# A change to a kernel

A Trainium2 kernel in Tile for eight cores. Each change is traced through the code before it is run; then its result is given, and at the end why.

## The inputs

From the reference program:

~~~python
D_MODEL = 1024
BATCH = 1
SEQ = 2048
DEPTH = 1
PLE_DIM = 256
RWKV_HEAD_DIM = 64
RWKV_WIDTH = D_MODEL // 2
RWKV_HEADS = RWKV_WIDTH // RWKV_HEAD_DIM
DECAY_LORA = 64
AAA_LORA = 64
GATE_LORA = 128
POOL_WINDOWS = (2, 4, 8, 16)
POOL_GROUPS = len(POOL_WINDOWS)
POOL_WIDTH = D_MODEL // 2
POOL_GROUP_DIM = POOL_WIDTH // POOL_GROUPS
N_BRANCHES = 2
D_FF = 4 * D_MODEL
RMS_EPS = 1e-6
GN_EPS = 64e-5
L2_EPS = 1e-12
RWKV_COLS = 3 * RWKV_WIDTH + DECAY_LORA + AAA_LORA + GATE_LORA
GATE_COLS = N_BRANCHES * D_MODEL
D_IN = RWKV_COLS + POOL_WIDTH + GATE_COLS
kernel_name = "hybrid_rwkv7_multipool_gated"
_first_inputs = setup_float32
~~~

The reference program's inputs, by name, type and shape, before any split over the cores:

~~~text
x: bfloat16 [1, 2048, 1024]
p: bfloat16 [1, 1, 2048, 256]
g_mix: bfloat16 [1, 1024]
w_in: bfloat16 [1, 1024, 4352]
mu_shift: bfloat16 [1, 1792]
w0: bfloat16 [1, 512]
w_decay_up: bfloat16 [1, 64, 512]
a0: bfloat16 [1, 512]
w_aaa_up: bfloat16 [1, 64, 512]
w_gate_up: bfloat16 [1, 128, 512]
k_k: bfloat16 [1, 512]
k_a: bfloat16 [1, 512]
r_k: bfloat16 [1, 8, 64]
ln_x_w: bfloat16 [1, 512]
ln_x_b: bfloat16 [1, 512]
pool_w: bfloat16 [1, 4, 128, 128]
pool_scale: bfloat16 [1, 512]
b_gates: bfloat16 [1, 2048]
w_out_a: bfloat16 [1, 512, 1024]
w_out_b: bfloat16 [1, 512, 1024]
w_o: bfloat16 [1, 1024, 1024]
g_mlp: bfloat16 [1, 1024]
w_ff1: bfloat16 [1, 1024, 4096]
w_ff2: bfloat16 [1, 4096, 1024]
g_ple: bfloat16 [1, 1024]
w_ple_gate: bfloat16 [1, 1024, 1024]
w_ple_proj: bfloat16 [1, 256, 1024]
g_final: bfloat16 [1024]
~~~

## The kernel

This version passes the check below. Parts that the changes do not touch are left out, as marked.

~~~python
import math
from concourse import mybir
import concourse.bass as bass
import concourse.replica_groups as rg
F32 = mybir.dt.float32
BF = mybir.dt.bfloat16
H16 = mybir.dt.float16
U16 = mybir.dt.uint16
I32 = mybir.dt.int32
ALU = mybir.AluOpType
ACT = mybir.ActivationFunctionType
MUL, ADD, SUB, MAX = ALU.mult, ALU.add, ALU.subtract, ALU.max
T = 256
HALO = 16
D = 1024
NW = 11
CDEC = 0.5 * math.exp(-0.5)
def input_shard_spec():
    return {"p": (None, None, ("core_a", "core_b", "hbm"), None)}
def kernel(tc, ins, outs):
    nc = tc.nc
    out = outs[0]
    V, S, G_, PE = nc.vector, nc.scalar, nc.gpsimd, nc.tensor
# ... lines 24 to 26 left out
    with es:
# ... lines 28 to 30 left out
        cp = es.enter_context(tc.tile_pool(name="cp", bufs=1))
        def mmps(shape, dt=F32, tag="mm", bufs=3):
            return ps.tile(shape, dt, name="ps_" + tag, tag=tag, bufs=bufs)
        def scps(shape, dt=F32):
            return mmps(shape, dt, tag="sc", bufs=5)
        def chunk(ap2d, k0, nk, c0, ncol):
            t = wp.tile([128, nk, ncol], BF, name="w", tag="w")
            src = ap2d[k0 * 128:(k0 + nk) * 128, c0:c0 + ncol].rearrange("(k p) c -> p k c", p=128)
            nc.sync.dma_start(out=t[:], in_=src)
            return t
        x2d = ins["x"][0]
        x_own = cp.tile([128, 2, D], BF, name="x_own")
        x_halo = cp.tile([HALO, D], BF, name="x_halo")
        AQ, GQ = nc.scalar, nc.gpsimd
        tabl = cp.tile([128, 2], F32, name="tabl")
        V.memset(tabl[:], 0.0)
        S.activation(out=tabl[:, 0:1], in_=tabl[:, 1:2], func=ACT.Exp)
        mg_ = cp.tile([128, 8, T], BF, name="merged")
        warm = mg_[:, 0:2, :].rearrange("p a t -> p (a t)")
# ... lines 50 to 56 stand in the diff
        trf = cp.tile([128, 129], F32, name="trf")
        V.memset(trf[:], 1.0)
        G_.affine_select(out=idf[:], in_=idf[:], pattern=[[-1, 128]], compare_op=ALU.is_equal, fill=0.0, base=0, channel_multiplier=1)
        wps = mmps([128, 512])
        for q in range(14):
            PE.matmul(wps[:], lhsT=warm[:, 0:128], rhs=warm, start=True, stop=True)
# ... lines 63 to 79 stand in the diff
        wl = cp.tile([128, 512], BF, name="wl")
        wd = cp.tile([128, 512], BF, name="wd")
        wg = cp.tile([128, 512], BF, name="wg")
        V.memset(wd[64:128, :], 0.0)
        def param_rows(gi_, grp):
            prow = cp.tile([48, 128], BF, name=f"prow{gi_}")
            V.memset(prow[:], 0.0)
            off = 0
            for name, n, q in grp:
                src = ins[name][0]
                if name == "r_k":
                    src = src.rearrange("h n -> (h n)")
                q.dma_start(out=prow[off:off + n, :], in_=src.rearrange("(j p) -> j p", p=128))
                rows[name] = off + 48 * gi_
# ... lines 94 to 105 stand in the diff
        V.tensor_copy(ident[:], idf[:])
        id16 = cp.tile([128, 128], H16, name="id16")
        V.tensor_copy(id16[:], idf[:])
        cmat = cp.tile([128, 128], BF, name="cmat")
        bones = cp.tile([128, 128], BF, name="bones")
        V.memset(bones[:], 0.0)
        V.memset(bones[0:64, 0:64], 1.0)
        V.memset(bones[64:128, 64:128], 1.0)
        V.scalar_tensor_tensor(out=cmat[:], in0=bones[:], scalar=-1.0 / 64, in1=ident[:], op0=MUL, op1=ADD)
        bsel = cp.tile([128, 2], BF, name="bsel")
# ... lines 116 to 122 left out
        def rsqrt(v, pool, nm):
            shp = list(v.shape)
            y = pool.tile(shp, F32, name="rsy_" + nm, tag="rsy_" + nm, bufs=2)
            hv = pool.tile(shp, F32, name="rsh_" + nm, tag="rsh_" + nm, bufs=2)
            t = pool.tile(shp, F32, name="rst_" + nm, tag="rst_" + nm, bufs=2)
            V.tensor_scalar(out=y[:].bitcast(I32), in0=v.bitcast(I32), scalar1=-0.5, scalar2=1597463007.0, op0=MUL, op1=ADD)
            V.tensor_scalar(out=hv[:], in0=v, scalar1=-0.5, scalar2=None, op0=MUL)
            for it in range(2):
                V.tensor_tensor(out=t[:], in0=y[:], in1=hv[:], op=MUL)
                V.tensor_tensor(out=t[:], in0=t[:], in1=y[:], op=MUL)
                V.scalar_tensor_tensor(out=(v if it == 1 else y[:]), in0=t[:], scalar=1.5, in1=y[:], op0=ADD, op1=MUL)
# ... lines 134 to 141 stand in the diff
            PE.transpose(pp_[:], prows[gi_][:], ident[0:48, 0:48])
            V.tensor_copy(pvs[gi_][:], pp_[:])
        def parn(name, j, n):
            o = rows[name]
            return pvs[o // 48][:, o % 48 + j:o % 48 + j + n]
        def par(name, j):
            return parn(name, j, 1)
        def derived(name, n, s1, s2=None):
            t = cp.tile([128, n], F32, name="dv_" + name)
            if s2 is None:
                V.tensor_scalar(out=t[:], in0=parn(name, 0, n), scalar1=s1, scalar2=None, op0=MUL)
            else:
# ... lines 154 to 165 stand in the diff
        fp = es3.enter_context(tc.tile_pool(name="fp", bufs=1))
        thg = fp.tile([128, 16, T], H16, name="thg")
        m2 = fp.tile([128, 8, T], BF, name="m2")
        hT = fp.tile([128, 8, HALO + T], H16, name="hT")
        otT = fp.tile([128, 4, T], BF, name="otT")
        es2 = contextlib.ExitStack()
        es2.__enter__()
        bp = es2.enter_context(tc.tile_pool(name="poolb", bufs=1))
        rp = es2.enter_context(tc.tile_pool(name="rp", bufs=1))
        vv = rp.tile([128, 4, T], H16, name="vv")
# ... lines 176 to 182 stand in the diff
        rz = rp.tile([128, 4, T], H16, name="rz")
        k2 = rp.tile([128, 4, T], H16, name="k2")
        EI = rp.tile([128, 8, 128], F32, name="EI")
        xg = rp.tile([128, T], H16, name="xg")
        XR = rp.tile([128, 8, 768], H16, name="XR")
        TT = rp.tile([128, 16, 128], H16, name="TT")
        VT = rp.tile([128, 8, 2, 64], H16, name="VT")
        WU = rp.tile([128, 16, 128], H16, name="WU")
        BD = rp.tile([128, 2, 4, 128], H16, name="BD")
        BDT = rp.tile([128, 2, 4, 128], H16, name="BDT")
        PSI = rp.tile([128, 2, 4, 64], H16, name="PSI")
        XP = rp.tile([128, 4, 192], H16, name="XP")
        with tc.tile_pool(name="prepa", bufs=1) as pp:
            h = pp.tile([128, 2, D], H16, name="h")
            hh = pp.tile([HALO, D], H16, name="hh")
            junk = pp.tile([128, D], BF, name="junk")
            ss = pp.tile([128, 3], F32, name="ss")
            V.memset(ss[:], 1.0)
            junk2 = pp.tile([128, D], BF, name="junk2")
            S.activation(out=junk[:], in_=x_own[:, 0, :], func=ACT.Square, accum_out=ss[:, 0:1])
            V.scalar_tensor_tensor(out=junk2[:], in0=x_own[:, 1, :], scalar=1.0, in1=x_own[:, 1, :], op0=MUL, op1=MUL, accum_out=ss[:, 1:2])
            S.activation(out=junk[0:HALO, :], in_=x_halo[:], func=ACT.Square, accum_out=ss[0:HALO, 2:3])
            for c0, c1 in ((0, 2), (2, 3)):
                V.tensor_scalar(out=ss[:, c0:c1], in0=ss[:, c0:c1], scalar1=1.0 / D, scalar2=1e-6, op0=MUL, op1=ADD)
                G_.tensor_tensor(out=ss[:, c0:c1], in0=ss[:, c0:c1], in1=nh3[:, c0:c1], op=ALU.pow)
            hs = pp.tile([HALO, 1], F32, name="hs")
# ... lines 209 to 215 stand in the diff
                    PE.transpose(tp[:, HALO + i * 128:HALO + (i + 1) * 128], h[:, i, k * 128:(k + 1) * 128], id16[:])
                PE.transpose(tp[:, 0:HALO], hh[:, k * 128:(k + 1) * 128], id16[0:HALO, 0:HALO])
                if k % 2 == 0:
                    S.activation(out=hT[:, k, :], in_=tp[:], func=ACT.Copy, scale=par("g_mix", k))
                else:
                    V.tensor_scalar(out=hT[:, k, :], in0=tp[:], scalar1=par("g_mix", k), scalar2=None, op0=MUL)
        def zmm(w, half, n0, n):
            z = mmps([128, n])
            for k in range(8):
                PE.matmul(z[:], lhsT=w[:, k, half * 128:(half + 1) * 128], rhs=hT[:, k, n0:n0 + n], start=(k == 0), stop=(k == 7))
            return z
        def shifted(w, half, ct, dst):
            z = zmm(w, half, HALO - 1, T + 1)
# ... lines 229 to 269 stand in the diff
            shifted(w_lora, 0, 12, lw[:])
            S.activation(out=lwd[0:64, :], in_=lw[0:64, :], func=ACT.Tanh)
            dth = pp.tile([128, 2, 512], H16, name="dth")
            for c in range(2):
# ... lines 274 to 322 stand in the diff
        ctab = cp.tile([128, 8, 4, 16], F32, name="ctab")
        for gi, win in enumerate((2, 4, 8, 16)):
            V.memset(ctab[:, :, gi, :], 1.0 / win)
            V.tensor_scalar(out=ctab[:, 0, gi, :], in0=cnt[:], scalar1=1.0 / win, scalar2=None, op0=MAX)
        param_rows(1, (("b_gates", 16, GQ), ("pool_scale", 4, GQ), ("ln_x_w", 4, GQ), ("ln_x_b", 4, GQ), ("g_mlp", 8, GQ), ("g_ple", 8, GQ)))
# ... lines 328 to 379 stand in the diff
                return t[:, us, :].rearrange("p u (m x) -> p u m x", x=2 * b)
            def step1(li, hf):
                b = LEV[li]
                nb = 64 // b
                P1 = P1F[li]
                p1 = scps([128, 8, nb, b])
                for g in range(2):
                    us = slice(hf * 8 + g * 4, hf * 8 + g * 4 + 4)
                    for i in range(4):
                        u = hf * 8 + g * 4 + i
                        PE.matmul(p1[:, g * 4 + i, :, :], lhsT=GM[:, u, 0, :], rhs=lr(TM[:, u, :], b)[:, :, 0:b], start=True, stop=True)
                    V.copy_predicated(lr4(P1, us, b)[:, :, :, 0:b], mlev[:, 2 + li, :].rearrange("p (m i) -> p m i", i=b).unsqueeze(1).to_broadcast([128, 4, nb, b]), p1[:, g * 4:g * 4 + 4])
            def step2(li, g4):
# ... lines 393 to 395 left out
                us = slice(g4 * 4, g4 * 4 + 4)
                t2 = scps([128, 2, 4, nb, b])
                for i in range(4):
                    u = g4 * 4 + i
                    if li < 5:
                        PE.matmul(t2[:, 0, i, :, :], lhsT=TT[:, u, :], rhs=lr(P1[:, u, :], b)[:, :, 0:b], start=True, stop=True)
                    PE.matmul(t2[:, 1, i, :, :], lhsT=P1[:, u, :], rhs=lr(TT[:, u, :], b)[:, :, b:2 * b], start=True, stop=True)
                if li < 5:
                    if g4 % 2 == 0:
                        V.tensor_copy(lr4(TM, us, b)[:, :, :, 0:b], t2[:, 0])
                    else:
                        S.activation(out=lr4(TM, us, b)[:, :, :, 0:b], in_=t2[:, 0], func=ACT.Copy)
                S.activation(out=lr4(TT, us, b)[:, :, :, b:2 * b], in_=t2[:, 1], func=ACT.Copy)
            step1(0, 0)
# ... lines 410 to 416 stand in the diff
                    if li < 5:
                        step1(li + 1, hf)
            for g4 in range(4):
# ... lines 420 to 429 stand in the diff
                    cj = c * 4 + j
# ... lines 431 to 440 stand in the diff
                    V.tensor_tensor(out=BD[hs_, c, :, hs_], in0=f[hs_, :, 0:64], in1=el[hs_].to_broadcast([64, 4, 64]), op=MUL)
                V.tensor_tensor(out=PSI[:, c, :, :], in0=f[:, :, 64:128], in1=el.to_broadcast([128, 4, 64]), op=MUL)
                bt = scps([128, 4, 128], H16)
                for j in range(4):
                    PE.transpose(bt[:, j, :], BD[:, c, j, :], id16[:])
                S.activation(out=BDT[:, c, :, :], in_=bt[:], func=ACT.Copy)
            ft = scps([128, 4, 128])
            for j in range(4):
                PE.matmul(ft[:, j, :], lhsT=BD[:, 0, j, :], rhs=BDT[:, 1, j, :], start=True, stop=True)
# ... lines 450 to 454 left out
        with tc.tile_pool(name="post", bufs=1, reuse_waits="tile") as qp:
            with tc.collective(replica_groups=[list(range(8))], shared_outs=[XR[:]], sems=1) as cc:
                (recv,) = cc.sems
                inc = cc.remote_dma_broadcast_einops(XR[:], XP[:].rearrange("p j f -> p (j f)"), remote_sem=recv, repeat="R p f -> S p R f")
                cc.wait_inc(recv, inc, acquire=[XR[:]])
            if True:
# ... lines 461 to 484 left out
                for ch in range(4, 8):
                    w = chunk(w_in, 0, 8, 2304 + 256 * ch, 256)
                    for i in range(2):
                        z = zmm(w, i, HALO, T)
                        S.activation(out=thg[:, 2 * ch + i, :], in_=z[:], func=ACT.Tanh, scale=0.5, bias=hbg[:, 2 * ch + i:2 * ch + i + 1])
            for hf in range(2):
                w = chunk(w_in, 0, 8, 256 * hf, 256)
                for i in range(2):
                    shifted(w, i, 2 * hf + i, rz[:, 2 * hf + i, :])
# ... lines 494 to 511 stand in the diff
                        for j in range(0, 4, 2):
                            g = scps([128, 2, 2, 128])
                            for i in range(2):
                                rhs = AR[hs_, j + i, c, 1, :]
# ... lines 516 to 522 stand in the diff
                    q = scps([128, 4, 128])
                    yl = scps([128, 4, 128])
                    for j in range(4):
                        cj = c * 4 + j
                        for h_ in range(2):
                            hs_ = slice(h_ * 64, (h_ + 1) * 64)
                            u = unit(h_, c, j)
                            PE.matmul(q[hs_, j, :], lhsT=WU[:, u, 0:64], rhs=GM[:, u, 1, :], start=True, stop=True)
                            PE.matmul(yl[hs_, j, :], lhsT=WU[:, u, 64:128], rhs=GM[:, u, 1, :], start=True, stop=False)
# ... lines 532 to 557 left out
            for h_ in range(2):
                hs_ = slice(h_ * 64, (h_ + 1) * 64)
                V.tensor_copy(BDS[hs_, 0, :, hs_], s0[hs_, :, :])
                V.tensor_tensor(out=BDS[hs_, 1, :, hs_], in0=sm[hs_, :, :], in1=PSI[hs_, 0, :, :], op=ADD)
            yt = qp.tile([128, 4, T], H16, name="yt")
            ysq = qp.tile([128, 4, T], BF, name="ysq")
            for c in range(2):
                y = scps([128, 4, 128])
                for j in range(4):
# ... lines 567 to 585 stand in the diff
                    PE.matmul(mx[:], lhsT=pwt[:, gi, :], rhs=pooled[:, gi, :], start=True, stop=True)
                    S.activation(out=mixed[:, gi, :], in_=mx[:], func=ACT.Copy, scale=par("pool_scale", gi))
                for hf in range(2):
                    w = chunk(ins["w_out_b"][0], 0, 4, 512 * hf, 512)
                    for i in range(4):
                        ct = hf * 4 + i
# ... lines 592 to 598 left out
                for k in range(2):
                    tp = mmps([128, T], BF)
# ... lines 601 to 616 left out
        m1p_cm = tc.tile_pool(name="m1p", bufs=1, reuse_waits="tile")
        m1p = m1p_cm.__enter__()
        for hf in range(2):
# ... lines 620 to 630 left out
        lp = es.enter_context(tc.tile_pool(name="lp", bufs=1, reuse_waits="tile"))
        xT = lp.tile([128, 8, T], BF, name="xT")
        for k in range(8):
            tp = scps([128, T], BF)
# ... lines 635 to 683 left out
        G_.dma_start(out=gf[:], in_=ins["g_final"][:].partition_broadcast(128))
# ... lines 685 to 693 left out
        for i in range(2):
            for n in range(2):
                for q in range(4):
                    for hl, xx in enumerate((x1h, x1l)):
                        PE.matmul(y2[i][n][:, q * 128:(q + 1) * 128], lhsT=xx[:, 4 * n + q, i * 128:(i + 1) * 128], rhs=ident[:], start=(q == 0 and hl == 0), stop=False)
        w2 = []
        def ff2(i, ci):
            n, q = ci % 2, ci // 2
            for k in range(4):
                PE.matmul(y2[i][n][:], lhsT=uT[:, 4 * q + k, i * 128:(i + 1) * 128], rhs=w2[ci][:, k, :], start=False, stop=(q == 7 and k == 3))
        wpg = lp.tile([128, 8, D], H16, name="wpg")
# ... lines 705 to 711 stand in the diff
            V.tensor_scalar(out=sp[:, 2 * w:2 * w + 1], in0=sp[:, 2 * w:2 * w + 1], scalar1=1.0 / D, scalar2=1e-6, op0=MUL, op1=ADD)
            V.scalar_tensor_tensor(out=rs[:, w:w + 1], in0=sp[:, 2 * w + 1:2 * w + 2], scalar=1.0 / D, in1=sp[:, 2 * w:2 * w + 1], op0=MUL, op1=ADD)
            G_.tensor_tensor(out=rs[:, w:w + 1], in0=rs[:, w:w + 1], in1=nhalf[:, 0:1], op=ALU.pow)
        def ple(i):
            x2 = lp.tile([128, D], F32, name="x2", tag="x2", bufs=2)
            sp = lp.tile([128, 4], F32, name="sp", tag="sp", bufs=2)
            rs = lp.tile([128, 2], F32, name="rs", tag="rs", bufs=2)
            jk = lp.tile([128, 512], BF, name="jk", tag="jk", bufs=1)
# ... lines 720 to 728 left out
            for n in range(2):
                tp = scps([128, 4, 128], H16)
# ... lines 731 to 755 left out
            else:
                for q in range(NP[i]):
                    src = x3g[:, q * w_:(q + 1) * w_]
# ... lines 759 to 792 left out
~~~

## The check

Each version is built for the chip and then run in the instruction-level simulator with its race detector on. The run must end, and the outputs must be finite and agree with the reference within bounds. A version can fail by a data race, a semaphore race, a deadlock, NaN or inf, wrong values, a read of memory that it has not written, or a refusal by the build. The simulator fills memory that was never written with NaN and refuses most reads of bytes that still belong to an earlier tile. Tile gives a tile its slot at its first write; tiles of one tag take their slots in the order in which the code first writes them, while other ready work may be reordered; a deadlock over slots is found when the kernel is built.

## Change 1, to the kernel above

~~~diff
--- before.py
+++ after.py
@@ -50,7 +50,7 @@
         V.memset(warm, 0.0)
         idf = cp.tile([128, 128], F32, name="idf")
         V.memset(idf[:], 1.0)
-        mf = cp.tile([128, 256], F32, name="mf")
+        mf = cp.tile([128, 128], F32, name="mf")
         V.memset(mf[:], 1.0)
         mlf = cp.tile([128, 8, 64], F32, name="mlf")
         V.memset(mlf[:], 1.0)
@@ -63,17 +63,6 @@
         for i in range(2):
             nc.sync.dma_start(out=x_own[:, i, :], in_=x2d[bass.ds(pid * T + i * 128, 128), :])
         nc.sync.dma_start(out=x_halo[:], in_=x2d[bass.ds((pid * T + 2048 - HALO) % 2048, HALO), :])
-        for q in range(2):
-            G_.affine_select(out=mf[:, q * 128:(q + 1) * 128], in_=mf[:, q * 128:(q + 1) * 128], pattern=[[1, 128]],
-                             compare_op=ALU.is_ge, fill=0.0, base=q - 1, channel_multiplier=-1)
-        G_.affine_select(out=trf[:], in_=trf[:], pattern=[[1, 129]], compare_op=ALU.is_ge, fill=0.0, base=-1, channel_multiplier=-1)
-        G_.affine_select(out=mlf[:, 0, :], in_=mlf[:, 0, :], pattern=[[-2, 64]], compare_op=ALU.is_equal, fill=0.0, base=-1, channel_multiplier=1)
-        G_.affine_select(out=mlf[:, 1, :], in_=mlf[:, 1, :], pattern=[[-2, 64]], compare_op=ALU.is_equal, fill=0.0, base=0, channel_multiplier=1)
-        LEV = [2, 4, 8, 16, 32, 64]
-        for li, b in enumerate(LEV):
-            m = mlf[:, 2 + li, :].rearrange("p (m i) -> p m i", i=b)
-            G_.affine_select(out=m, in_=m, pattern=[[-2 * b, 64 // b], [0, b]], compare_op=ALU.is_ge, fill=0.0, base=-b, channel_multiplier=1)
-            G_.affine_select(out=m, in_=m, pattern=[[2 * b, 64 // b], [0, b]], compare_op=ALU.is_ge, fill=0.0, base=2 * b - 1, channel_multiplier=-1)
         w_in = ins["w_in"][0]
         rows = {}
         prows = []
@@ -94,12 +83,12 @@
                 off += n
             prows.append(prow)
         param_rows(0, (("g_mix", 8, AQ), ("mu_shift", 14, AQ), ("k_k", 4, AQ), ("a0", 4, nc.sync), ("k_a", 4, nc.sync), ("r_k", 4, nc.sync)))
+        w_lora = chunk(w_in, 0, 8, 1536, 256)
         w_k = [chunk(w_in, 0, 8, 512 + 256 * hf, 256) for hf in range(2)]
-        w_lora = chunk(w_in, 0, 8, 1536, 256)
         GQ.dma_start(out=wd[0:64, :], in_=ins["w_decay_up"][0])
         GQ.dma_start(out=wd[64:65, :], in_=ins["w0"][:])
         GQ.dma_start(out=wl[64:128, :], in_=ins["w_aaa_up"][0])
-        mg = cp.tile([128, 2, 128], U16, name="mg")
+        mg = cp.tile([128, 1, 128], U16, name="mg")
         mlev = cp.tile([128, 8, 64], U16, name="mlev")
         tri = cp.tile([128, 129], H16, name="tri")
         ident = cp.tile([128, 128], BF, name="ident")
@@ -134,8 +123,6 @@
         flag = cp.tile([128, 8], F32, name="flag")
         V.memset(flag[:], 1.0)
         V.memset(flag[:, 0:1], 0.0)
-        lnh = cp.tile([128, 1], F32, name="lnh")
-        V.memset(lnh[:], math.log(0.5))
         pvs = [cp.tile([128, 48], F32, name=f"pv{q}") for q in range(2)]
         def param_cols(gi_):
             pp_ = scps([128, 48], BF)
@@ -154,12 +141,6 @@
                 V.tensor_scalar(out=t[:], in0=parn(name, 0, n), scalar1=s1, scalar2=s2, op0=MUL, op1=ADD)
             return t
         param_cols(0)
-        omm = derived("mu_shift", 14, -1.0, 1.0)
-        nha0 = derived("a0", 4, -0.5)
-        tmk = derived("k_a", 4, -1.0, 2.0)
-        hrk = derived("r_k", 4, 0.5)
-        nka = cp.tile([128, 4], F32, name="nka")
-        V.tensor_scalar(out=nka[:], in0=parn("k_a", 0, 4), scalar1=-1.0, scalar2=None, op0=MUL)
         ppt = cp.tile([128, 2, D], BF, name="ppt")
         es3 = contextlib.ExitStack()
         es3.__enter__()
@@ -176,7 +157,6 @@
         AR = rp.tile([128, 4, 2, 2, 128], BF, name="AR")
         nbt = rp.tile([128, 4, T], BF, name="nbt")
         kt = rp.tile([128, 4, T], BF, name="kt")
-        gm = rp.tile([128, 4, T], H16, name="gm")
         bv = rp.tile([128, 4, T], F32, name="bv")
         GM = rp.tile([128, 16, 4, 128], H16, name="GM")
         TM = rp.tile([128, 16, 128], H16, name="TM")
@@ -209,7 +189,12 @@
             V.tensor_tensor(out=hs[:], in0=ss[0:HALO, 2:3], in1=flag[0:HALO, bass.ds(pid, 1)], op=MUL)
             for i in range(2):
                 V.tensor_scalar(out=h[:, i, :], in0=x_own[:, i, :], scalar1=ss[:, i:i + 1], scalar2=None, op0=MUL)
-            V.tensor_scalar(out=hh[:], in0=x_halo[:], scalar1=hs[:], scalar2=None, op0=MUL)
+            S.activation(out=hh[:], in_=x_halo[:], func=ACT.Copy, scale=hs[:])
+            omm = derived("mu_shift", 14, -1.0, 1.0)
+            nha0 = derived("a0", 4, -0.5)
+            tmk = derived("k_a", 4, -0.5, 1.0)
+            nka = cp.tile([128, 4], F32, name="nka")
+            V.tensor_scalar(out=nka[:], in0=parn("k_a", 0, 4), scalar1=-0.5, scalar2=None, op0=MUL)
             for k in range(8):
                 tp = mmps([128, HALO + T], H16)
                 for i in range(2):
@@ -229,41 +214,39 @@
             tmp = rp.tile([128, T], F32, name="shtmp", tag="shtmp", bufs=3)
             S.activation(out=tmp[:], in_=z[:, 0:T], func=ACT.Copy, scale=par("mu_shift", ct))
             V.scalar_tensor_tensor(out=dst, in0=z[:, 1:T + 1], scalar=omm[:, ct:ct + 1], in1=tmp[:], op0=MUL, op1=ADD)
-        V.tensor_copy(tri[:], trf[:])
-        V.tensor_copy(mg[:].rearrange("p q t -> p (q t)"), mf[:])
-        V.tensor_copy(mlev[:], mlf[:])
+        G_.affine_select(out=mf[:], in_=mf[:], pattern=[[1, 128]], compare_op=ALU.is_ge, fill=0.0, base=-1, channel_multiplier=-1)
+        G_.affine_select(out=trf[:], in_=trf[:], pattern=[[1, 129]], compare_op=ALU.is_ge, fill=0.0, base=-1, channel_multiplier=-1)
+        G_.affine_select(out=mlf[:, 0, :], in_=mlf[:, 0, :], pattern=[[-2, 64]], compare_op=ALU.is_equal, fill=0.0, base=-1, channel_multiplier=1)
+        G_.affine_select(out=mlf[:, 1, :], in_=mlf[:, 1, :], pattern=[[-2, 64]], compare_op=ALU.is_equal, fill=0.0, base=0, channel_multiplier=1)
+        LEV = [2, 4, 8, 16, 32, 64]
+        for li, b in enumerate(LEV):
+            m = mlf[:, 2 + li, :].rearrange("p (m i) -> p m i", i=b)
+            G_.affine_select(out=m, in_=m, pattern=[[-2 * b, 64 // b], [0, b]], compare_op=ALU.is_ge, fill=0.0, base=-b, channel_multiplier=1)
+            G_.affine_select(out=m, in_=m, pattern=[[2 * b, 64 // b], [0, b]], compare_op=ALU.is_ge, fill=0.0, base=2 * b - 1, channel_multiplier=-1)
+        G_.tensor_copy(tri[:], trf[:])
+        G_.tensor_copy(mg[:, 0, :], mf[:, 0:128])
+        G_.tensor_copy(mlev[:].rearrange("p a b -> p (a b)"), mlf[:].rearrange("p a b -> p (a b)"))
         identb = id16[:].unsqueeze(1).to_broadcast([128, 16, 128])
-        for q in range(16):
-            G_.memset(GM[:, q, :, :].rearrange("p b c -> p (b c)"), 0.0)
-        G_.memset(BD[:].rearrange("p a b c -> p (a b c)"), 0.0)
+        for q in range(8):
+            G_.memset(GM[:, 2 * q:2 * q + 2, 0:4:2, :], 0.0)
         for q in range(4):
+            G_.tensor_copy(TM[:, 4 * q:4 * q + 4, :], identb[:, 4 * q:4 * q + 4, :])
             G_.tensor_copy(TT[:, 4 * q:4 * q + 4, :], identb[:, 4 * q:4 * q + 4, :])
-            G_.tensor_copy(TM[:, 4 * q:4 * q + 4, :], identb[:, 4 * q:4 * q + 4, :])
-        def compact_sums(src):
-            n2 = scps([128, 2, 8])
+        def unit(h_, c, j):
+            return (j // 2) * 8 + h_ * 4 + c * 2 + j % 2
+        def compact_sums(src, js):
+            n2 = scps([128, 2, 2 * len(js)])
             for c in range(2):
-                for j in range(4):
-                    PE.matmul(n2[:, c, 2 * j:2 * j + 2], lhsT=src[:, j, c * 128:(c + 1) * 128], rhs=bsel[:], start=True, stop=True)
+                for q, j in enumerate(js):
+                    PE.matmul(n2[:, c, 2 * q:2 * q + 2], lhsT=src[:, j, c * 128:(c + 1) * 128], rhs=bsel[:], start=True, stop=True)
             return n2
-        def expand(src_bf, j):
-            e = scps([128, T])
-            for c in range(2):
-                PE.matmul(e[:, c * 128:(c + 1) * 128], lhsT=src_bf[:, c * 8 + 2 * j:c * 8 + 2 * j + 2, :].rearrange("p a b -> p (a b)"), rhs=ident[:], start=True, stop=True)
+        def expand(src_bf, js, nj):
+            e = scps([128, 2, T])
+            for i, j in enumerate(js):
+                for c in range(2):
+                    PE.matmul(e[:, i, c * 128:(c + 1) * 128], lhsT=src_bf[:, (c * nj + j) * 2:(c * nj + j) * 2 + 2, :].rearrange("p a b -> p (a b)"), rhs=ident[:], start=True, stop=True)
             return e
         with tc.tile_pool(name="prepb", bufs=1) as pp:
-            kz = pp.tile([128, 4, T], H16, name="kz")
-            sq = pp.tile([128, 4, T], BF, name="sq", tag="tmp2k", bufs=3)
-            for hf in range(2):
-                for i in range(2):
-                    j = 2 * hf + i
-                    shifted(w_k[hf], i, 4 + j, kz[:, j, :])
-                    S.activation(out=sq[:, j, :], in_=kz[:, j, :], func=ACT.Square, scale=par("k_k", j))
-            n2 = compact_sums(sq)
-            rnf = pp.tile([128, 2, 8], F32, name="rnf")
-            rnb = pp.tile([128, 16, 64], BF, name="rnb")
-            V.tensor_scalar(out=rnf[:], in0=n2[:], scalar1=1e-24, scalar2=None, op0=MAX)
-            rn16 = rnf[:].rearrange("p a b -> p (a b)")
-            rsqrt(rn16, pp, "kk")
             lw = pp.tile([128, T], H16, name="lw")
             lwd = pp.tile([128, T], H16, name="lwd")
             V.memset(lwd[64:128, :], 1.0)
@@ -274,49 +257,58 @@
                 u = scps([128, 512])
                 PE.matmul(u[:], lhsT=lwd[:, c * 128:(c + 1) * 128], rhs=wd[:], start=True, stop=True)
                 S.activation(out=dth[:, c, :], in_=u[:], func=ACT.Tanh, scale=0.5)
-            V.tensor_scalar(out=dth[:], in0=dth[:], scalar1=1.0, scalar2=None, op0=ADD)
-            V.tensor_copy(rnb[:], rn16.unsqueeze(2).to_broadcast([128, 16, 64]))
+                V.tensor_scalar(out=dth[:, c, :], in0=dth[:, c, :], scalar1=1.0, scalar2=None, op0=ADD)
             mth = pp.tile([128, 4, T], H16, name="mth")
+            EX = pp.tile([128, 8, 128], F32, name="EX")
+            EN = pp.tile([128, 8, 128], F32, name="EN")
+            mthm = pp.tile([128, 4, T], H16, name="mthm")
+            kz = pp.tile([128, 4, T], H16, name="kz")
+            kkz = pp.tile([128, 4, T], H16, name="kkz")
+            sq = pp.tile([128, 4, T], BF, name="sq")
+            kk = pp.tile([128, 4, T], H16, name="kk")
+            b2 = pp.tile([128, 4, T], H16, name="b2")
             for jj in range(2):
                 u = scps([128, 2, T])
                 for i in range(2):
                     j = 2 * jj + i
                     PE.matmul(u[:, i, :], lhsT=wl[64:128, j * 128:(j + 1) * 128], rhs=lw[64:128, :], start=True, stop=True)
                     S.activation(out=mth[:, j, :], in_=u[:, i, :], func=ACT.Tanh, scale=-0.5, bias=nha0[:, j:j + 1])
-            EX = pp.tile([128, 8, 128], F32, name="EX")
-            EN = pp.tile([128, 8, 128], F32, name="EN")
-            for j in range(4):
-                LL = scps([128, 2, 256])
-                for c in range(2):
-                    PE.matmul(LL[:, c, 0:129], lhsT=dth[:, c, j * 128:(j + 1) * 128], rhs=tri[:], start=True, stop=True)
-                S.activation(out=EX[:, 2 * j:2 * j + 2, :], in_=LL[:, :, 0:128], func=ACT.Exp, scale=-CDEC)
-                S.activation(out=EN[:, 2 * j:2 * j + 2, :], in_=LL[:, :, 1:129], func=ACT.Exp, scale=CDEC, bias=lnh[:])
-                S.activation(out=EI[:, 2 * j:2 * j + 2, :], in_=LL[:, :, 1:129], func=ACT.Exp, scale=-CDEC)
+                for j in (2 * jj, 2 * jj + 1):
+                    LL = scps([128, 2, 256])
+                    for c in range(2):
+                        PE.matmul(LL[:, c, 0:129], lhsT=dth[:, c, j * 128:(j + 1) * 128], rhs=tri[:], start=True, stop=True)
+                    S.activation(out=EX[:, 2 * j:2 * j + 2, :], in_=LL[:, :, 0:128], func=ACT.Exp, scale=-CDEC)
+                    S.activation(out=EN[:, 2 * j:2 * j + 2, :], in_=LL[:, :, 1:129], func=ACT.Exp, scale=CDEC)
+                    S.activation(out=EI[:, 2 * j:2 * j + 2, :], in_=LL[:, :, 1:129], func=ACT.Exp, scale=-CDEC)
+                P = slice(2 * jj, 2 * jj + 2)
+                V.tensor_scalar(out=mthm[:, P, :], in0=mth[:, P, :], scalar1=0.5, scalar2=-0.5, op0=MUL, op1=ADD)
+                for j in (2 * jj, 2 * jj + 1):
+                    V.tensor_scalar(out=k2[:, j, :], in0=mth[:, j, :], scalar1=nka[:, j:j + 1], scalar2=tmk[:, j:j + 1], op0=MUL, op1=ADD)
             ELC = EI[:, :, 127].rearrange("p (j c) -> p j c", c=2)
-            kk = pp.tile([128, 4, T], H16, name="kk")
-            for j in range(4):
-                e = expand(rnb, j)
-                V.scalar_tensor_tensor(out=kk[:, j, :], in0=kz[:, j, :], scalar=par("k_k", j), in1=e[:], op0=MUL, op1=MUL)
-            mthm = pp.tile([128, 4, T], H16, name="mthm")
-            V.tensor_scalar(out=mthm[:], in0=mth[:], scalar1=-1.0, scalar2=None, op0=ADD)
-            kk8 = kk[:].rearrange("p j (c t) -> p (j c) t", c=2)
-            V.tensor_tensor(out=AR[:, :, :, 0, :].rearrange("p j c t -> p (j c) t"), in0=kk8, in1=EX[:], op=MUL)
-            b2 = pp.tile([128, 4, T], H16, name="b2", tag="tmp2k", bufs=3)
-            V.tensor_tensor(out=b2[:], in0=mthm[:], in1=kk[:], op=MUL)
-            V.tensor_tensor(out=nbt[:].rearrange("p j (c t) -> p (j c) t", c=2), in0=b2[:].rearrange("p j (c t) -> p (j c) t", c=2), in1=EN[:], op=MUL)
-            for j in range(4):
-                S.activation(out=k2[:, j, :], in_=mth[:, j, :], func=ACT.Identity, scale=nka[:, j:j + 1], bias=tmk[:, j:j + 1])
-            V.tensor_tensor(out=k2[:], in0=k2[:], in1=kz[:], op=MUL)
-            V.tensor_tensor(out=kt[:].rearrange("p j (c t) -> p (j c) t", c=2), in0=k2[:].rearrange("p j (c t) -> p (j c) t", c=2), in1=EN[:], op=MUL)
-            for hf in range(2):
-                w = chunk(w_in, 0, 8, 1024 + 256 * hf, 256)
+            def cv(t, P):
+                return t[:, P, :].rearrange("p j (c t) -> p (j c) t", c=2)
+            for jj in range(2):
+                P = slice(2 * jj, 2 * jj + 2)
+                E8 = slice(4 * jj, 4 * jj + 4)
                 for i in range(2):
-                    shifted(w, i, 8 + 2 * hf + i, vv[:, 2 * hf + i, :])
-            shifted(w_lora, 1, 13, xg[:])
-            S.activation(out=xg[:], in_=xg[:], func=ACT.Tanh, scale=0.5)
-            V.tensor_scalar(out=xg[:], in0=xg[:], scalar1=0.5, scalar2=0.5, op0=MUL, op1=ADD)
-        def unit(h_, c, j):
-            return h_ * 8 + c * 4 + j
+                    j = 2 * jj + i
+                    shifted(w_k[jj], i, 4 + j, kz[:, j, :])
+                    V.tensor_scalar(out=kkz[:, j, :], in0=kz[:, j, :], scalar1=par("k_k", j), scalar2=None, op0=MUL)
+                    V.tensor_tensor(out=sq[:, j, :], in0=kkz[:, j, :], in1=kkz[:, j, :], op=MUL)
+                n2 = compact_sums(sq, (2 * jj, 2 * jj + 1))
+                rnf = pp.tile([128, 2, 4], F32, name="rnf", tag="rnf", bufs=2)
+                rnb = pp.tile([128, 8, 64], BF, name="rnb", tag="rnb", bufs=2)
+                V.tensor_scalar(out=rnf[:], in0=n2[:], scalar1=1e-24, scalar2=None, op0=MAX)
+                rn8 = rnf[:].rearrange("p a b -> p (a b)")
+                rsqrt(rn8, pp, "kk")
+                V.tensor_copy(rnb[:], rn8.unsqueeze(2).to_broadcast([128, 8, 64]))
+                V.tensor_tensor(out=k2[:, P, :], in0=k2[:, P, :], in1=kz[:, P, :], op=MUL)
+                V.tensor_tensor(out=cv(kt, P), in0=cv(k2, P), in1=EN[:, E8, :], op=MUL)
+                e = expand(rnb, (0, 1), 2)
+                V.tensor_tensor(out=kk[:, P, :], in0=kkz[:, P, :], in1=e[:], op=MUL)
+                V.tensor_tensor(out=AR[:, P, :, 0, :].rearrange("p j c t -> p (j c) t"), in0=cv(kk, P), in1=EX[:, E8, :], op=MUL)
+                V.tensor_tensor(out=b2[:, P, :], in0=mthm[:, P, :], in1=kk[:, P, :], op=MUL)
+                V.tensor_tensor(out=cv(nbt, P), in0=cv(b2, P), in1=EN[:, E8, :], op=MUL)
         cnt = cp.tile([128, 16], F32, name="cnt")
         G_.iota(cnt[:], pattern=[[1, 16]], base=1, channel_multiplier=0, allow_small_or_imprecise_dtypes=True)
         V.reciprocal(cnt[:], cnt[:])
@@ -328,52 +320,69 @@
         GQ.dma_start(out=wg[:], in_=ins["w_gate_up"][0])
         param_cols(1)
         hbg = derived("b_gates", 16, 0.5)
-        with tc.tile_pool(name="inv", bufs=1, reuse_waits="tile") as ip:
-            def preset():
-                t = ip.tile([128, 16, 128], H16, name="P1F", tag="P1F", bufs=4)
+        if True:
+            xrf = XR[:].rearrange("p r f -> p (r f)")
+            pbuf = [xrf[:, 2048 * q:2048 * q + 2048].rearrange("p (u t) -> p u t", u=16) for q in range(3)]
+            pbuf.append(mg_[:].rearrange("p a t -> p (a t)").bitcast(H16).rearrange("p (u t) -> p u t", u=16))
+            TK = [ppt[:].rearrange("p a t -> p (a t)")[:, 1024 * q:1024 * q + 1024].rearrange("p (u t) -> p u t", u=8) for q in range(2)]
+            TK.append(otT[:].rearrange("p a t -> p (a t)").rearrange("p (u t) -> p u t", u=8))
+            X2 = m2[:, 0:4, :].rearrange("p a t -> p (a t)").bitcast(H16).rearrange("p (u t) -> p u t", u=8)
+            def preset(li):
+                t = pbuf[li % 4]
                 for q in range(4):
                     G_.tensor_copy(t[:, 4 * q:4 * q + 4, :], identb[:, 4 * q:4 * q + 4, :])
                 return t
-            P1F = [preset() for _ in range(3)]
-            TK = ip.tile([128, 8, 3, 128], BF, name="TK")
-            X2 = ip.tile([128, 8, 128], H16, name="X2")
-            for h_ in range(2):
-                hs_ = slice(h_ * 64, (h_ + 1) * 64)
-                tA = scps([128, 8, 64])
-                for c in range(2):
-                    for j in range(4):
-                        PE.matmul(tA[:, c * 4 + j, :], lhsT=AR[hs_, j, c, 0, :], rhs=nbt[hs_, j, c * 128:(c + 1) * 128:2], start=True, stop=True)
-                V.copy_predicated(TM[:, h_ * 8:h_ * 8 + 8, 0::2], mlev[:, 0, :].unsqueeze(1).to_broadcast([128, 8, 64]), tA[:])
-                tB = scps([128, 8, 64])
-                for c in range(2):
-                    for j in range(4):
-                        PE.matmul(tB[:, c * 4 + j, :], lhsT=nbt[hs_, j, c * 128:(c + 1) * 128], rhs=AR[hs_, j, c, 0, 1::2], start=True, stop=True)
-                V.copy_predicated(TT[:, h_ * 8:h_ * 8 + 8, 1::2], mlev[:, 1, :].unsqueeze(1).to_broadcast([128, 8, 64]), tB[:])
-                for c in range(2):
-                    for j in range(0, 4, 2):
+            P1F = [preset(q) for q in range(3)]
+            def gram(jp):
+                for h_ in range(2):
+                    hs_ = slice(h_ * 64, (h_ + 1) * 64)
+                    t = scps([128, 2, 4, 64])
+                    us = slice(8 * jp + 4 * h_, 8 * jp + 4 * h_ + 4)
+                    for c in range(2):
+                        for i in range(2):
+                            j = 2 * jp + i
+                            PE.matmul(t[:, 0, c * 2 + i, :], lhsT=AR[hs_, j, c, 0, :], rhs=nbt[hs_, j, c * 128:(c + 1) * 128:2], start=True, stop=True)
+                            PE.matmul(t[:, 1, c * 2 + i, :], lhsT=nbt[hs_, j, c * 128:(c + 1) * 128], rhs=AR[hs_, j, c, 0, 1::2], start=True, stop=True)
+                    V.copy_predicated(TM[:, us, 0::2], mlev[:, 0, :].unsqueeze(1).to_broadcast([128, 4, 64]), t[:, 0])
+                    V.copy_predicated(TT[:, us, 1::2], mlev[:, 1, :].unsqueeze(1).to_broadcast([128, 4, 64]), t[:, 1])
+                for h_ in range(2):
+                    hs_ = slice(h_ * 64, (h_ + 1) * 64)
+                    for c in range(2):
                         g = scps([128, 2, 2, 128])
                         for i in range(2):
-                            rhs = AR[hs_, j + i, c, 0, :]
-                            PE.matmul(g[:, i, 0, :], lhsT=nbt[hs_, j + i, c * 128:(c + 1) * 128], rhs=rhs, start=True, stop=True)
-                            PE.matmul(g[:, i, 1, :], lhsT=kt[hs_, j + i, c * 128:(c + 1) * 128], rhs=rhs, start=True, stop=True)
-                        u = unit(h_, c, j)
+                            j = 2 * jp + i
+                            rhs = AR[hs_, j, c, 0, :]
+                            PE.matmul(g[:, i, 0, :], lhsT=nbt[hs_, j, c * 128:(c + 1) * 128], rhs=rhs, start=True, stop=True)
+                            PE.matmul(g[:, i, 1, :], lhsT=kt[hs_, j, c * 128:(c + 1) * 128], rhs=rhs, start=True, stop=True)
+                        u = unit(h_, c, 2 * jp)
                         V.copy_predicated(GM[:, u:u + 2, 0:4:2, :], mg[:, 0, :].unsqueeze(1).unsqueeze(1).to_broadcast([128, 2, 2, 128]), g[:])
-            for c in range(2):
-                vps = scps([128, 4, 128])
-                for j in range(4):
-                    PE.matmul(vps[:, j, :], lhsT=vv[:, j, c * 128:(c + 1) * 128], rhs=cmat[:], start=True, stop=True)
-                S.activation(out=VT[:, c * 4:c * 4 + 4, :, :].rearrange("p j h v -> p j (h v)"), in_=vps[:], func=ACT.Copy)
-                for j in range(4):
-                    tp = scps([128, 3, 128], BF)
-                    PE.transpose(tp[:, 0, :], nbt[:, j, c * 128:(c + 1) * 128], ident[:])
-                    PE.transpose(tp[:, 1, :], kt[:, j, c * 128:(c + 1) * 128], ident[:])
-                    PE.transpose(tp[:, 2, :], AR[:, j, c, 0, :], ident[:])
-                    S.activation(out=TK[:, c * 4 + j, :, :], in_=tp[:], func=ACT.Copy)
-                x2 = scps([128, 4, 128])
-                for j in range(4):
-                    for h_ in range(2):
-                        PE.matmul(x2[:, j, h_ * 64:(h_ + 1) * 64], lhsT=GM[:, unit(h_, c, j), 2, :], rhs=VT[:, c * 4 + j, h_, :], start=True, stop=True)
-                S.activation(out=X2[:, c * 4:c * 4 + 4, :], in_=x2[:], func=ACT.Copy)
+            def values():
+                for hf in range(2):
+                    w = chunk(w_in, 0, 8, 1024 + 256 * hf, 256)
+                    for i in range(2):
+                        shifted(w, i, 8 + 2 * hf + i, vv[:, 2 * hf + i, :])
+                shifted(w_lora, 1, 13, xg[:])
+                S.activation(out=xg[:], in_=xg[:], func=ACT.Tanh, scale=0.5)
+                V.tensor_scalar(out=xg[:], in0=xg[:], scalar1=0.5, scalar2=0.5, op0=MUL, op1=ADD)
+            def token_major():
+                for c in range(2):
+                    vps = scps([128, 4, 128])
+                    for j in range(4):
+                        PE.matmul(vps[:, j, :], lhsT=vv[:, j, c * 128:(c + 1) * 128], rhs=cmat[:], start=True, stop=True)
+                    S.activation(out=VT[:, c * 4:c * 4 + 4, :, :].rearrange("p j h v -> p j (h v)"), in_=vps[:], func=ACT.Copy)
+                    for q in range(3):
+                        tp = scps([128, 4, 128], BF)
+                        for j in range(4):
+                            src = (nbt[:, j, c * 128:(c + 1) * 128], kt[:, j, c * 128:(c + 1) * 128], AR[:, j, c, 0, :])[q]
+                            PE.transpose(tp[:, j, :], src, ident[:])
+                        S.activation(out=TK[q][:, c * 4:c * 4 + 4, :], in_=tp[:], func=ACT.Copy)
+                    x2 = scps([128, 4, 128])
+                    for j in range(4):
+                        for h_ in range(2):
+                            PE.matmul(x2[:, j, h_ * 64:(h_ + 1) * 64], lhsT=GM[:, unit(h_, c, j), 2, :], rhs=VT[:, c * 4 + j, h_, :], start=True, stop=True)
+                    S.activation(out=X2[:, c * 4:c * 4 + 4, :], in_=x2[:], func=ACT.Copy)
+            gram(0)
+            gram(1)
             def lr(ap, b):
                 return ap.rearrange("p (m x) -> p m x", x=2 * b)
             def lr4(t, us, b):
@@ -410,7 +419,10 @@
             step1(0, 1)
             for li in range(6):
                 if li + 3 < 6:
-                    P1F.append(preset())
+                    P1F.append(preset(li + 3))
+                if li == 1:
+                    values()
+                    token_major()
                 for hf in range(2):
                     step2(li, 2 * hf)
                     step2(li, 2 * hf + 1)
@@ -420,10 +432,11 @@
                 wu = scps([128, 4, 128])
                 for i in range(4):
                     u = g4 * 4 + i
-                    h_, cj = u // 8, u % 8
-                    PE.matmul(wu[:, i, 0:64], lhsT=TT[:, u, :], rhs=TK[:, cj, 2, h_ * 64:(h_ + 1) * 64], start=True, stop=True)
+                    h_, cj = u // 4 % 2, u // 2 % 2 * 4 + u // 8 * 2 + u % 2
+                    PE.matmul(wu[:, i, 0:64], lhsT=TT[:, u, :], rhs=TK[2][:, cj, h_ * 64:(h_ + 1) * 64], start=True, stop=True)
                     PE.matmul(wu[:, i, 64:128], lhsT=TT[:, u, :], rhs=X2[:, cj, h_ * 64:(h_ + 1) * 64], start=True, stop=True)
                 S.activation(out=WU[:, g4 * 4:g4 * 4 + 4, :], in_=wu[:], func=ACT.Copy)
+            G_.memset(BD[:].rearrange("p a b c -> p (a b c)"), 0.0)
             for c in range(2):
                 f = scps([128, 4, 128])
                 for j in range(4):
@@ -431,10 +444,10 @@
                     for h_ in range(2):
                         hs_ = slice(h_ * 64, (h_ + 1) * 64)
                         u = unit(h_, c, j)
-                        PE.matmul(f[hs_, j, 0:64], lhsT=TK[:, cj, 0, hs_], rhs=WU[:, u, 0:64], start=True, stop=False)
+                        PE.matmul(f[hs_, j, 0:64], lhsT=TK[0][:, cj, hs_], rhs=WU[:, u, 0:64], start=True, stop=False)
                         PE.matmul(f[hs_, j, 0:64], lhsT=ident[:, hs_], rhs=ident[:, hs_], start=False, stop=True)
-                        PE.matmul(f[hs_, j, 64:128], lhsT=TK[:, cj, 0, hs_], rhs=WU[:, u, 64:128], start=True, stop=False)
-                        PE.matmul(f[hs_, j, 64:128], lhsT=TK[:, cj, 1, hs_], rhs=VT[:, cj, h_, :], start=False, stop=True)
+                        PE.matmul(f[hs_, j, 64:128], lhsT=TK[0][:, cj, hs_], rhs=WU[:, u, 64:128], start=True, stop=False)
+                        PE.matmul(f[hs_, j, 64:128], lhsT=TK[1][:, cj, hs_], rhs=VT[:, cj, h_, :], start=False, stop=True)
                 el = ELC[:, :, c].unsqueeze(2)
                 for h_ in range(2):
                     hs_ = slice(h_ * 64, (h_ + 1) * 64)
@@ -494,18 +507,24 @@
             V.tensor_tensor(out=AR[:, :, :, 1, :].rearrange("p j c t -> p (j c) t"), in0=rz[:].rearrange("p j (c t) -> p (j c) t", c=2), in1=EI[:], op=MUL)
             with tc.issue_after(last_mm.ins if hasattr(last_mm, 'ins') else last_mm):
                 prod = qp.tile([128, 4, T], H16, name="prod")
+                V.tensor_tensor(out=prod[:], in0=rz[:], in1=k2[:], op=MUL)
+                bnr = qp.tile([128, 4, 128], BF, name="bnr")
                 for j in range(4):
-                    V.scalar_tensor_tensor(out=prod[:, j, :], in0=rz[:, j, :], scalar=hrk[:, j:j + 1], in1=k2[:, j, :], op0=MUL, op1=MUL)
+                    V.tensor_scalar(out=bnr[:, j, :], in0=bones[:], scalar1=par("r_k", j), scalar2=None, op0=MUL)
                 for jj in range(2):
                     e = scps([128, 2, T])
-                    PE.matmul(e[:], lhsT=bones[:], rhs=prod[:, 2 * jj:2 * jj + 2, :], start=True, stop=True)
+                    for i in range(2):
+                        PE.matmul(e[:, i, :], lhsT=bnr[:, 2 * jj + i, :], rhs=prod[:, 2 * jj + i, :], start=True, stop=True)
                     V.tensor_tensor(out=bv[:, 2 * jj:2 * jj + 2, :], in0=e[:], in1=vv[:, 2 * jj:2 * jj + 2, :], op=MUL)
+                gmw = EI[:].rearrange("p a t -> p (a t)").rearrange("p (j t) -> p j t", j=4)
+                gmb = qp.tile([128, 4, T], F32, name="gmb")
                 for jj in range(2):
                     e = scps([128, 2, T])
                     for i in range(2):
                         j = 2 * jj + i
                         PE.matmul(e[:, i, :], lhsT=wg[:, j * 128:(j + 1) * 128], rhs=xg[:], start=True, stop=True)
-                    S.activation(out=gm[:, 2 * jj:2 * jj + 2, :], in_=e[:], func=ACT.Copy)
+                        S.activation(out=gmw[:, j, :], in_=e[:, i, :], func=ACT.Copy, scale=par("ln_x_w", j))
+                        V.scalar_tensor_tensor(out=gmb[:, j, :], in0=bv[:, j, :], scalar=par("ln_x_b", j), in1=e[:, i, :], op0=ADD, op1=MUL)
                 for h_ in range(2):
                     hs_ = slice(h_ * 64, (h_ + 1) * 64)
                     for c in range(2):
@@ -516,7 +535,9 @@
                                 PE.matmul(g[:, i, 0, :], lhsT=nbt[hs_, j + i, c * 128:(c + 1) * 128], rhs=rhs, start=True, stop=True)
                                 PE.matmul(g[:, i, 1, :], lhsT=kt[hs_, j + i, c * 128:(c + 1) * 128], rhs=rhs, start=True, stop=True)
                             u = unit(h_, c, j)
-                            V.copy_predicated(GM[:, u:u + 2, 1:4:2, :], mg[:, 1, :].unsqueeze(1).unsqueeze(1).to_broadcast([128, 2, 2, 128]), g[:])
+                            S.activation(out=GM[:, u:u + 2, 1:4:2, :], in_=g[:], func=ACT.Copy)
+                            G_.affine_select(out=GM[:, u:u + 2, 1:4:2, :], in_=GM[:, u:u + 2, 1:4:2, :], pattern=[[0, 2], [0, 2], [1, 128]],
+                                             compare_op=ALU.is_ge, fill=0.0, base=0, channel_multiplier=-1)
                 QT = qp.tile([128, 8, 128], H16, name="QT")
                 YL = qp.tile([128, 8, 128], F32, name="YL")
                 for c in range(2):
@@ -567,19 +588,20 @@
                     PE.matmul(y[:, j, :], lhsT=BDS[:, c, j, :], rhs=QT[:, c * 4 + j, :], start=True, stop=True)
                 V.tensor_tensor(out=yt[:, :, c * 128:(c + 1) * 128], in0=y[:], in1=YL[:, c * 4:c * 4 + 4, :], op=ADD)
             S.activation(out=ysq[:], in_=yt[:], func=ACT.Square)
-            n2 = compact_sums(ysq)
+            yn = qp.tile([128, 4, T], F32, name="yn")
+            V.tensor_tensor(out=yn[:], in0=yt[:], in1=gmw, op=MUL)
+            n2 = compact_sums(ysq, range(4))
             gnf = qp.tile([128, 2, 8], F32, name="gnf")
             gnb = qp.tile([128, 16, 64], BF, name="gnb")
             V.tensor_scalar(out=gnf[:], in0=n2[:], scalar1=1.0 / 64, scalar2=64e-5, op0=MUL, op1=ADD)
             gn16 = gnf[:].rearrange("p a b -> p (a b)")
             rsqrt(gn16, qp, "gn")
             V.tensor_copy(gnb[:], gn16.unsqueeze(2).to_broadcast([128, 16, 64]))
-            yn = qp.tile([128, 4, T], F32, name="yn")
-            for j in range(4):
-                e = expand(gnb, j)
-                V.scalar_tensor_tensor(out=yn[:, j, :], in0=yt[:, j, :], scalar=par("ln_x_w", j), in1=e[:], op0=MUL, op1=MUL)
-                V.scalar_tensor_tensor(out=yn[:, j, :], in0=yn[:, j, :], scalar=par("ln_x_b", j), in1=bv[:, j, :], op0=ADD, op1=ADD)
-                V.tensor_tensor(out=otT[:, j, :], in0=yn[:, j, :], in1=gm[:, j, :], op=MUL)
+            for jj in range(2):
+                P = slice(2 * jj, 2 * jj + 2)
+                e = expand(gnb, (2 * jj, 2 * jj + 1), 4)
+                V.tensor_tensor(out=yn[:, P, :], in0=yn[:, P, :], in1=e[:], op=MUL)
+                V.tensor_tensor(out=otT[:, P, :], in0=yn[:, P, :], in1=gmb[:, P, :], op=ADD)
             with tc.issue_after(last_mm.ins if hasattr(last_mm, 'ins') else last_mm):
                 for gi in range(4):
                     mx = mmps([128, T])
@@ -705,7 +727,7 @@
         for k in range(8):
             wt = lp.tile([128, D], BF, name="wt", tag="wt", bufs=2)
             G_.dma_start(out=wt[:], in_=ins["w_ple_gate"][0, k * 128:(k + 1) * 128, :])
-            V.tensor_scalar(out=wpg[:, k, :], in0=wt[:], scalar1=par("g_ple", k), scalar2=None, op0=MUL)
+            G_.tensor_scalar(out=wpg[:, k, :], in0=wt[:], scalar1=par("g_ple", k), scalar2=None, op0=MUL)
         nhalf = lp.tile([128, 2], F32, name="nhalf")
         V.memset(nhalf[:], -0.5)
         def rstd(sp, rs, w):
~~~

### Trace

1. The hunks, in order.
   - `mf` shrinks to [128,128], and the mask builds move from before the parameter loads to after `shifted`.
   - `w_lora` is chunked before `w_k` (tag "w"). `mg` becomes [128,1,128], and `lnh`, `hrk` and `gm` go.
   - `omm`, `nha0`, `tmk` and `nka` move into prepa, the last two with halved constants. `hh` moves to ScalarE.
   - `GM` is zeroed in blocks 0 and 2 only, `unit` is renumbered, and `compact_sums` and `expand` take pairs.
   - prepb is reordered by pairs of j.
   - The inv pool goes: `pbuf`, `TK` and `X2` alias `XR`, `mg_`, `ppt`, `otT` and `m2`. `values` and `token_major` move to li == 1, and the `BD` memset moves later.
   - In post, `bnr`, `gmw` (over `EI`) and `gmb` are new. `GM` blocks 1 and 3 are written whole by ScalarE, then cut by `affine_select`. The group norm is refactored, and the `wpg` scaling goes to GpSimd.

2. Do the halved constants agree? With a = (1-mth)/2, 1+(a-1)ka = 1-0.5ka-0.5ka·mth, which is `tmk` plus `nka`·mth. `mthm` = 0.5mth-0.5 = -a, and `EN` loses its ln(0.5) bias. The factor 2 of the old `k2` was cancelled by `hrk` = 0.5·r_k; now plain r_k sits in `bnr` rows, which are the contraction axis. The values agree.

3. Is `unit` consistent? (h=1, c=0, j=3) gives 8+4+0+1 = 13. The inverse gives h_ = 13//4%2 = 1, and cj = 13//2%2*4 + 13//8*2 + 13%2 = 0+2+1 = 3. For jp=1, h_=1, `us` is 12..15, and t index c*2+i = 1 lands on 13. The last unit, (1,1,3), is 15. Pairs `u:u+2` hold j and j+1. Closed.

4. Pair indices: `rnb` is [128,8,64], and `(c*nj+j)*2` with c=1, j=1, nj=2 takes 6:8, matching n2's c*4+2q. `gnb` with nj=4 reaches 14:16. `e` is 2*256*4 = 2048 bytes, and the gram tile `t` is 2*4*64*4 = 2048 bytes, one bank each. Each start=True group in gram and expand is a single matmul, so cleared bits harm no partial sum.

5. Do the aliases fit? `XR` has 8*768 = 6144 fp16 elements, or three times 2048; `mg_` has 2048, `ppt` 2*1024, `otT` 1024, and `m2[:, 0:4, :]` 1024. All match. `preset(4)` at li=1 rewrites `pbuf[0]`, whose last reads are in step2(0), one trip earlier. `preset(5)` at li=2 rewrites `pbuf[1]` after step2(1). Tile orders these through access history. The warm matmuls read `mg_` well before `preset(3)`.

6. Can a peer write `XR` while it still serves as P1 storage? `shared_outs=[XR[:]]` names it to the collective, and all P1 uses precede that statement. How the ready signal is held back is not printed. No printed line lets a peer bypass it.

7. Does a load of `ppt` or a write of `m2` precede the aliasing? From their creation to the WU loop nearly every line is printed and none writes them. Later writes follow the TK and X2 reads in program order and get WAR waits.

8. Could `w_lora` starve the "w" tag? It is now the first chunk and is read last, in `shifted(w_lora, 1, 13, ...)`, after two value chunks. The bufs of `wp` stand in left-out lines. The two `w_k` slots are free by then, so a free-pool allocator needs no more than three slots. No failure is shown.

9. `gmw` overwrites `EI`. Its printed readers, the AR block 1 multiply and `ELC` in the f loop, come earlier. Lines 532 to 557 are left out. Space: qp grows by 1 KiB (`bnr`) and 4 KiB (`gmb`), and rp drops 2 KiB; the inv pool's 24 KiB goes. A total cannot be formed.

10. GM blocks 1 and 3: who writes them first, now that the memset skips them? `S.activation(out=GM[:, u:u+2, 1:4:2, :], in_=g[:], func=ACT.Copy)` writes all 128 columns, and GpSimd then reads SBUF, not PSUM. The pattern [0,2],[0,2],[1,128] with base 0 and multiplier -1 keeps t >= p, the old `q=1` mask. The yl and q matmuls come after it. Coverage is closed.

11. Which values does that Copy put in fp16? Before, `copy_predicated` moved only t >= s out of the fp32 bank. Now the t < s half is converted too. There the entry is the sum over channels of r·EI[t] times b or k·EN[s], with exponent `CDEC`·(sum of dth from t to s). CDEC = 0.5·e^-0.5 = 0.303, and dth = 1+tanh lies in (0,2). At dth near 1 (a decay logit near 0), t=0, s=127 gives about 0.303·127 = 38.5, and e^38.5 is about 5e16. At the ceiling the exponent is 77. The fp16 limit is 65504, or e^11.1, which an average dth of 0.29 over 127 steps already reaches.

12. Does fp32 or bf16 storage upstream bound this? `EN` is F32, and `nbt`, `kt` and `AR` are BF, so e^38 passes through them finite into PSUM. The narrow element is `GM`, declared `H16`. No clamp stands between `g` and `GM`. So the masked half becomes inf for any channel of ordinary decay whose product with r and k is not vanishing.

13. Does the select remove it in time? `fill=0.0` replaces those elements, so the later matmuls should see zeros and no inf times zero arises. But the inf is written to SBUF and read by `G_.affine_select`. A check on values along the way would meet it there. The draw of `w0` and `w_decay_up` is not printed, so strong decay is likely rather than certain.

14. Remaining places: `hh` with `scale=hs[:]` is a per-partition operand of ScalarE on 16 partitions. `wpg` on GpSimd touches SBUF only. The `BD` memset precedes its diagonal writes. `gmb` takes one PSUM input, and Tile serialises the ScalarE and VectorE reads of that bank.

15. Weighing: algebra, indices, aliases and masks close on printed lines. The riskiest new access is the unmasked fp16 copy into `GM`, where the non-causal half can overflow before the select cuts it. The forecast is an infinity on the way, met at that copy; should the decays be mild or intermediate values go unchecked, the version would pass.

Verdict before the run: it produces NaN or inf (chance of passing: 45 in 100).

### Result

The version produced NaN or inf.

~~~text
concourse.bass_interp.WorkerFailure: Worker process crashed during simulation: 1 (exit code 1), 3 (exit code 1), 4 (exit code 1), 5 (exit code 1), 6 (exit code 1), 8 (exit code 1)
Worker 1 raised bass_rust.NonfiniteError: GM_213 has 20356 nonfinite elements, 31.060791015625%
(The other workers' errors are in this exception's `raised`, and on stderr.)
~~~

## Trying a fix

Steps 11 to 13 found this fault. `GM_213` is the `H16` tile `GM`; 20356 elements at 31.06 percent imply 65536, exactly the 128x2x2x128 view that the unmasked ScalarE Copy writes. The repair must bound each value before its fp16 conversion, in that instruction.

~~~diff
--- before.py
+++ after.py
@@ -536,5 +536,5 @@
                                 PE.matmul(g[:, i, 1, :], lhsT=kt[hs_, j + i, c * 128:(c + 1) * 128], rhs=rhs, start=True, stop=True)
                             u = unit(h_, c, j)
-                            S.activation(out=GM[:, u:u + 2, 1:4:2, :], in_=g[:], func=ACT.Copy)
+                            V.tensor_scalar(out=GM[:, u:u + 2, 1:4:2, :], in0=g[:], scalar1=-60000.0, scalar2=60000.0, op0=MAX, op1=ALU.min)
                             G_.affine_select(out=GM[:, u:u + 2, 1:4:2, :], in_=GM[:, u:u + 2, 1:4:2, :], pattern=[[0, 2], [0, 2], [1, 128]],
                                              compare_op=ALU.is_ge, fill=0.0, base=0, channel_multiplier=-1)
~~~

VectorE clamps in fp32 between -60000 and 60000, so every converted value is finite in fp16, and `affine_select` still zeroes the half with t < s. Kept entries should lie far inside the bounds. PSUM held the same products before the change. No tile or count is added. The risks left are the name `ALU.min`, the in-place fp16 select, the left-out readers of `EI`, and any later fault that the early stop hid. Chance of passing: 80 in 100.

The patched version passed the check.

The pass confirms that the overflow was the only fault the check met, and that `ALU.min` and the in-place select hold; the patched version was not run on a chip. The patch only quiets the check: the select zeroes the same half either way. "must bound each value ... in that instruction" is too narrow, since `V.copy_predicated` with a t ≥ s mask would also keep the overflow out, provided blocks 1 and 3 of `GM` are zeroed first, which the change no longer does, and the `q=1` mask is built again. The patch gives up ScalarE's evacuation of `g`, now VectorE's.

## Why change 1 failed

The rule, from the message and the code: the simulator raises `NonfiniteError` when an instruction such as `G_.affine_select` reads an inf from an intermediate tile, even if that instruction would replace it with `fill=0.0`. Before the change `V.copy_predicated` moved only t ≥ s out of fp32 PSUM.

On a chip only the checker objects: the code's `fill=0.0` replaces every t < s element before the `q` and `yl` matmuls read `GM`. Not run there.

The trace in hindsight. The forecast was right. Step 11 decided it, with step 12 finding no bound upstream and step 13 seeing that the select comes too late for a check along the way. Step 12's "the masked half becomes inf" is too wide if read as the whole half: the four blocks of one access hold 4 × 8128 = 32512 masked positions, more than the elements reported, and entries near the diagonal span only a few steps of decay.

The recount holds: 0.303·127 = 38.5, e^38.5 is about 5e16, and the mean dth that reaches 65504 is 11.09/38.5 = 0.29.

The result settles step 13's two doubts: the test's decay is strong enough, and intermediate values are checked. Step 8 left open the unprinted `bufs` of `wp`. Step 6 left open how the ready signal is held back, and step 9 (lines 532 to 557) rested on left-out lines. The patched version's pass fits all three closings.

To carry over. When a predicated copy out of fp32 PSUM becomes a full copy followed by a mask, bound the values in the masked half against the narrow destination dtype, since the simulator can stop on those values before the mask clears them.
